# A change to a kernel

A Trainium2 kernel in raw Bass. Each change is traced through the code before it is run; then its result is given, and at the end why.

## The inputs

From the reference program:

~~~python
D_MODEL = 1024
BATCH = 1
SEQ = 256
DEPTH = 1
HEAD_DIM = 64
MIX_WIDTH = D_MODEL
A_HEADS = (MIX_WIDTH // 2) // HEAD_DIM
A_KV_HEADS = 2
B_HEADS = (MIX_WIDTH - A_HEADS * HEAD_DIM) // HEAD_DIM
B_KV_HEADS = 2
A_W = A_HEADS * HEAD_DIM
A_KV_W = A_KV_HEADS * HEAD_DIM
B_W = B_HEADS * HEAD_DIM
B_KV_W = B_KV_HEADS * HEAD_DIM
IN_WIDTH = A_W + 2 * A_KV_W + B_W + 2 * B_KV_W
Q_BLOCK = 128
WINDOW = 128
GRID_W = 64
ROPE_THETA = 10000.0
REL_BUCKETS = 32
REL_MAX_DIST = 128
N_GROUPS = 4
EXPERTS_PER_GROUP = 8
TOP_K = 2
D_EXPERT = D_MODEL // 2
EPS = 1e-6
NEG_INF = -1e30
kernel_name = "hymba_axial_window_hmoe_encoder"
_drawn_inputs = setup_inputs
def setup_inputs(seed: int = 0) -> dict:
    key = jax.random.key(seed)
    ks = jax.random.split(key, 20)
    L, D, F = DEPTH, D_MODEL, D_EXPERT
    G, E = N_GROUPS, EXPERTS_PER_GROUP
    nrm = lambda k, shape, scale: jax.random.normal(k, shape, jnp.float32) * scale
    return {
        "x": nrm(ks[0], (BATCH, SEQ, D), 1.0),
        "norm1_g": 1.0 + nrm(ks[1], (L, D), 0.02),
        "w_in": nrm(ks[2], (L, D, IN_WIDTH), D ** -0.5),
        "qn_g": 1.0 + nrm(ks[3], (L, HEAD_DIM), 0.02),
        "kn_g": 1.0 + nrm(ks[4], (L, HEAD_DIM), 0.02),
        "sink": nrm(ks[5], (L, B_HEADS), 0.5),
        "rel_bias": nrm(ks[6], (REL_BUCKETS, B_HEADS), 0.5),
        "gnorm_a": 1.0 + nrm(ks[7], (L, A_W), 0.02),
        "gnorm_b": 1.0 + nrm(ks[8], (L, B_W), 0.02),
        "w_o": nrm(ks[9], (L, MIX_WIDTH, D), MIX_WIDTH ** -0.5),
        "norm2_g": 1.0 + nrm(ks[10], (L, D), 0.02),
        "w_group": nrm(ks[11], (L, D, G), D ** -0.5),
        "b_group": nrm(ks[12], (L, G), 0.01),
        "w_expert": nrm(ks[13], (L, D, G * E), D ** -0.5),
        "b_expert": nrm(ks[14], (L, G * E), 0.01),
        "w_gate": nrm(ks[15], (L, G, E, D, F), D ** -0.5),
        "w_up": nrm(ks[16], (L, G, E, D, F), D ** -0.5),
        "w_down": nrm(ks[17], (L, G, E, F, D), F ** -0.5),
        "final_g": 1.0 + nrm(ks[18], (D,), 0.02),
    }
def setup_inputs(seed=0):
    import zlib
    import numpy as np
    out = dict(_drawn_inputs(seed))
    spreads = {}
    factors = {'kn_g': 4.1,
     'sink': 8.0,
     'gnorm_a': 9.588,
     'gnorm_b': 10.763,
     'b_group': 26.473,
     'b_expert': 34.55,
     'final_g': 8.332,
     'norm2_g': 4.556}
    for name, (base, spread) in spreads.items():
        noise = np.random.default_rng([zlib.crc32(name.encode()), seed]).standard_normal(out[name].shape)
        drawn = base * np.exp(spread * noise) if base else spread * noise
        out[name] = __import__('jax').numpy.asarray(drawn.astype(out[name].dtype))
    for name, factor in factors.items():
        out[name] = (out[name] * factor).astype(out[name].dtype)
    return out
~~~

## The kernel

This version passes the check below. Parts that the changes do not touch are left out, as marked.

~~~python
from contextlib import ExitStack
import numpy as np
import concourse.bass as bass
from concourse import mybir
F32 = mybir.dt.float32
I32 = mybir.dt.int32
BF16 = mybir.dt.bfloat16
ALU = mybir.AluOpType
ACT = mybir.ActivationFunctionType
AX_X = mybir.AxisListType.X
P = 128
D = 1024
S = 256
TT = S // P
HD = 64
KC = D // P
IN_W = 1536
WINDOW = 128
BUCKETS = 32
GRID_W = 64
GROUPS, PER_GROUP = 4, 8
EXPERTS = GROUPS * PER_GROUP
F = D // 2
FC = F // P
EPS = 1e-6
NEG = -1e30
CAP = 64
HALF_CAP = CAP // 2
SLOT = 4096
RING = 11
PIECES = FC
LAST_PIECES = ((0, 1), (2,), (3,))
FIXED = 4
WAYS = (2, 2, 4, 4, 2, 2, 4, 4, 4, 4)
UNITS = len(WAYS)
WIDE = 2 * WAYS.count(2)
assert sum(WAYS) == EXPERTS
C_ID, C_UP, C_ONE, C_IOTA = 0, 128, 256, 384
C_ORD = C_IOTA + CAP
C_TIE = C_ORD + 8
C_TIE_COL = C_TIE + EXPERTS
C_E_COL = C_TIE_COL + 1
C_ALL = C_E_COL + 1
def shape_constants():
# ... lines 45 to 49 left out
    half = HD // 2
    inv = np.float32(10000.0) ** (-np.arange(0, half, 2, dtype=np.float32) / np.float32(half))
    row = np.repeat(np.arange(S // GRID_W), GRID_W).astype(np.float32)[:, None] * inv
    col = np.tile(np.arange(GRID_W), S // GRID_W).astype(np.float32)[:, None] * inv
    ang = np.concatenate([row, row, col, col], -1).reshape(TT, P, HD).transpose(1, 0, 2)
    sign = np.tile(np.repeat(np.array([-1.0, 1.0], np.float32), half // 2), 2)
# ... lines 56 to 70 left out
def bcast(ap, axis, n):
    v = ap.unsqueeze(axis)
    shape = list(v.shape)
    shape[axis] = n
    return v.broadcast_to(shape)
def fill_slot(f):
    return f % RING
def fill_count(f):
    return f // RING + 1
def ways(u):
    return WAYS[u]
def first_place(u):
    return sum(WAYS[v] for v in range(u) if WAYS[v] == WAYS[u]) + (WIDE if WAYS[u] == 4 else 0)
def fill_at(u, m, a):
    return 3 * sum(WAYS[:u]) + ways(u) * m + a
FILLED_BY = {fill_at(u, m, a): (u, m) for u in range(UNITS) for m in range(3) for a in range(ways(u))}
def build_encoder(nc, x, x_cols, gain_cols, norm1_g, w_in, qn_g, kn_g, sink, rel_bias, gnorm_a, gnorm_b, w_o, norm2_g,
                  w_group, b_group, w_expert, b_expert, w_gate, w_up, w_down, final_g, consts, rope, onehot, out):
    bias_line = nc.dram_tensor("bias_line", [8, 4 * P], F32, kind="Internal").ap()
# ... lines 90 to 96 left out
    with ExitStack() as ctx:
        def sb(name, cols, dt=F32, parts=P):
            return ctx.enter_context(nc.sbuf_tensor(name, [parts, cols], dt))
        def sem(name):
            return ctx.enter_context(nc.semaphore(name))
# ... lines 102 to 139 left out
        hTr = region_x[:].rearrange("p (c t) -> p c t", c=KC)
        xgT = region_x[:, 0:1024].rearrange("p (c s) -> p c s", c=KC)
        y_slots = region_x[:, 1024:2048]
        qk = region_q[:].rearrange("p (t b d) -> p t b d", t=TT, b=20)
        mixT = region_q[:, 0:2048].rearrange("p (g t c k) -> p g t c k", g=2, t=TT, c=4)
        hT = region_q[:, 0:512].rearrange("p (c s) -> p c s", c=FC)
        act_sb = region_q[:, 512:1024]
        act_c = act_sb.rearrange("p (k c) -> p c k", c=FC)
        silu_sb = region_q[:, 1024:1536]
        pick = region_q[:, 1536:1792].rearrange("p (t s) -> p t s", t=TT)
        pick_w = region_q[:, 1792:2048].rearrange("p (t s) -> p t s", t=TT)
        place_w = region_q[:, 2048:2304]
        qkT = region_t[:].rearrange("p (b t) -> p b t", b=10)
        hn = region_t[:, 0:2048].rearrange("p (t c k) -> p t c k", t=TT, c=KC)
        zeros = region_t[:, 0:640]
        v_sb = region_v[:].rearrange("p (t h d) -> p t h d", t=TT, h=4)
# ... lines 156 to 163 left out
        gT = sb("gT", 24)
        router_w = region_t[:, 2048:2048 + KC * 36].rearrange("p (c n) -> p c n", c=KC)
        router_b = sb("router_b", 36)
        sink_b = sb("sink_b", 8)
# ... lines 168 to 187 left out
        HALVES = [(t, slice(512 * half, 512 * half + 512)) for t in range(TT) for half in range(2)]
        at = [0]
        def scratch(n):
            at[0] += n
            return region_q[:, at[0] - n:at[0]]
# ... lines 193 to 196 left out
        rest, hot1, hot2, tied, w_first, w_second = (scratch(TT * EXPERTS).rearrange("p (t g e) -> p t g e", t=TT, g=GROUPS)
                                                     for _ in range(6))
        chosen = scratch(TT * EXPERTS).rearrange("p (t e) -> p t e", t=TT)
        over_max = scratch(1)
        wide_e, wide_hot = scratch(1), scratch(EXPERTS)
        counts, cap_e, above_cap = scratch(EXPERTS), scratch(EXPERTS), scratch(EXPERTS)
        key_row, key_col, place = scratch(EXPERTS), scratch(1), scratch(1)
        key_above, place_hot = scratch(EXPERTS), scratch(EXPERTS)
        ranks_T = region_v[:, 0:2 * TT * P]
        sorted_rw = region_t[:, 2048 + KC * 36:2048 + KC * 36 + 2 * TT * EXPERTS].rearrange("p (w t e) -> p w t e", w=2, t=TT)
        rank_s, weight_s = sorted_rw[:, 0], sorted_rw[:, 1]
        assert at[0] <= 1024
        ps = [ctx.enter_context(nc.psum_tensor(f"bank{b}", [P, 512], F32)) for b in range(8)]
        GATE, UP, GD0, GD1, TR, PW, SC0, SC1 = range(8)
        consts_in, x_in, small_in, line_stored, bias_in, gain_in = map(sem, ("consts_in", "x_in", "small_in", "line_stored", "bias_in", "gain_in"))
        xT_in = [sem(f"xT_in{k}") for k in range(4)]
        x1_in, onehot_in, g2_in, final_g_in, router_in, router_w_in = map(sem, ("x1_in", "onehot_in", "g2_in", "final_g_in", "router_in", "router_w_in"))
        w_in_in = [sem(f"w_in_in{c}") for c in range(KC)]
        w_o_in = [sem(f"w_o_in{g}") for g in range(2)]
        rope_in_sem = sem("rope_in")
        gate_pieces, up_half, down_pieces, first_pieces_in = map(sem, ("gate_pieces", "up_half", "down_pieces", "first_pieces_in"))
        last_in = [sem(f"last_down_in{c}") for c in range(len(LAST_PIECES))]
        slot_in = [sem(f"slot_in{s}") for s in range(RING)]
        zeros_ready, line_ready, line_cut, line_masked = map(sem, ("zeros_ready", "line_ready", "line_cut", "line_masked"))
        xT_ready, ssx_ready, rstd1_ready = map(sem, ("xT_ready", "ssx_ready", "rstd1_ready"))
        qkv_done, qkv_cut, rope_tables, squared, ssq_ready, rq_ready, roped, k_roped = map(sem, ("qkv_done", "qkv_cut", "rope_tables", "squared", "ssq_ready", "rq_ready", "roped", "k_roped"))
        qk_turned, qkT_ready, scored, max_ready, sink_ready, probs_ready, sink_done = map(sem, ("qk_turned", "qkT_ready", "scored", "max_ready", "sink_ready", "probs_ready", "sink_done"))
        probs_turned, probsT_dve, probsT_act, weighted_v, o_ready = map(sem, ("probs_turned", "probsT_dve", "probsT_act", "weighted_v", "o_ready"))
        sso_ready, ro_ready, mix_turned, mixT_ready, projected, h_added = map(sem, ("sso_ready", "ro_ready", "mix_turned", "mixT_ready", "projected", "h_added"))
        ss2_ready, rstd2_ready, hn_ready, h_turned, hTr_act, hTr_dve, routed, gexp_ready, e2_ready, router_ready = map(
            sem, ("ss2_ready", "rstd2_ready", "hn_ready", "h_turned", "hTr_act", "hTr_dve", "routed", "gexp_ready", "e2_ready", "router_ready"))
        gexp_asked, e2_asked, chosen_ready, ranked, counted, flag_ready = map(sem, ("gexp_asked", "e2_asked", "chosen_ready", "ranked", "counted", "flag_ready"))
        k_squared, ssk_ready, hg_ready = map(sem, ("k_squared", "ssk_ready", "hg_ready"))
        dve_chain, pool_chain = sem("dve_chain"), sem("pool_chain")
        pick_ready, pick_w_ready, gathered, picks_turned, xg_act, xg_dve = map(
            sem, ("pick_ready", "pick_w_ready", "gathered", "picks_turned", "xg_act", "xg_dve"))
        gate_done, up_done, silu_done, act_done, act_turned, hT_ready = map(sem, ("gate_done", "up_done", "silu_done", "act_done", "act_turned", "hT_ready"))
        down_done, y_ready, y_second, place_ready, scattered, sc_free = map(
            sem, ("down_done", "y_ready", "y_second", "place_ready", "scattered", "sc_free"))
        ov_turned, ov_nT, ov_free, ov_in, ov_gu, ov_silu, ov_act, ov_act_turned, ov_hT, ov_y, ov_added = map(
            sem, ("ov_turned", "ov_nT", "ov_free", "ov_in", "ov_gu", "ov_silu", "ov_act", "ov_act_turned", "ov_hT", "ov_y", "ov_added"))
        ssf_ready, rstdf_ready, out_ready, stored = map(sem, ("ssf_ready", "rstdf_ready", "out_ready", "stored"))
        ordered = sem("ordered")
        ranks_turned, ranks_cut, places_ready, ranks_sorted, sorted_ready, order_ready = map(
            sem, ("ranks_turned", "ranks_cut", "places_ready", "ranks_sorted", "sorted_ready", "order_ready"))
        KV, QB, QA = range(3)
        STEPS = [(g, jg, qt) for g in (1, 0) for qt in range(TT) for jg in range(2)]
        block = ctx.enter_context(nc.Block())
        @block.sync
        def _(sp):
            sp.dma_start(gT[:], gain_cols).then_inc(gain_in, 16)
            for c in range(KC):
                if c < 4:
                    sp.dma_start(xT[:, 2 * c:2 * c + 2, :], x_cols[:, 2 * c:2 * c + 2, :]).then_inc(xT_in[c], 16)
                sp.dma_start(w_in_sb[:, c, :], w_in_c[c]).then_inc(w_in_in[c], 16)
                if c == 5:
                    for t, arrived in enumerate((x_in, x1_in)):
                        sp.dma_start(h[:, t, :], x_t[t]).then_inc(arrived, 16)
            sp.dma_start(cst[:], consts).then_inc(consts_in, 16)
            sp.dma_start(rope_in, rope).then_inc(rope_in_sem, 16)
            sp.wait_ge(bias_in, 16)
            sp.dma_start(w_o_sb[1], w_o_c[:, 4:8, :]).then_inc(w_o_in[1], 16)
            def load(u, m, a, expert):
                f = fill_at(u, m, a)
                s = fill_slot(f)
                src = (gate_e, up_e, down_e)[m]
                sp.dma_start(slots[s], src[bass.ds(expert, 1)].rearrange("a p n -> (a p) n")).then_inc(slot_in[s], 16)
            def wait_used(f):
                u, m = FILLED_BY[f - RING]
                sp.wait_ge((gate_done, up_done, down_done)[m], (u + 1) * (2 if m == 2 else 1))
            for a in range(2):
                load(0, 0, a, a)
# ... lines 269 to 280 left out
            load(1, 1, 0, 2)
            sp.wait_ge(weighted_v, 8)
            load(1, 1, 1, 3)
            sp.wait_ge(projected, 8)
            load(1, 2, 0, 2)
            def order_of(u):
                e0 = first_place(u)
                return [sp.value_load(expert_at[0:1, e0 + a:e0 + a + 1], min_val=0, max_val=EXPERTS - 1) for a in range(ways(u))]
            down_fill, gate_fill = fill_at(1, 2, 1), fill_at(2, 0, 0)
            down_slot, gate_slot = slots[fill_slot(down_fill)], slots[fill_slot(gate_fill)]
            sp.wait_ge(order_ready, 1)
            experts = order_of(2)
            for c in range(PIECES):
                if c < PIECES - 1:
                    sp.wait_ge(gate_pieces, c + 1)
                else:
                    sp.wait_ge(gate_done, 1)
                cols = slice(c * SLOT // PIECES, (c + 1) * SLOT // PIECES)
                sp.dma_start(down_slot[:, cols], down_e[3][:, cols]).then_inc(first_pieces_in if c < PIECES - 1 else slot_in[fill_slot(down_fill)], 16)
                sp.dma_start(gate_slot[:, cols], gate_e[bass.ds(experts[0], 1), :, cols].rearrange("a p n -> (a p) n")).then_inc(
                    first_pieces_in if c < PIECES - 1 else slot_in[fill_slot(gate_fill)], 16)
            def load_piece(u, m, a, k, pieces):
                f = fill_at(u, m, a)
                s = fill_slot(f)
                cols = slice(k * SLOT // pieces, (k + 1) * SLOT // pieces)
                src = (gate_e, up_e, down_e)[m]
                sp.dma_start(slots[s][:, cols], src[bass.ds(experts[a], 1), :, cols].rearrange("a p n -> (a p) n")).then_inc(
                    slot_in[s] if k == pieces - 1 else first_pieces_in, 16)
            for k in range(2):
                if k == 0:
                    sp.wait_ge(up_half, 1)
                else:
                    sp.wait_ge(up_done, 1)
                load_piece(2, 0, 1, k, 2)
                load_piece(2, 0, 2, k, 2)
            for k in range(FC):
                if k < FC - 1:
                    sp.wait_ge(down_pieces, k + 1)
                else:
                    sp.wait_ge(down_done, 2)
                load_piece(2, 0, 3, k, FC)
                load_piece(2, 1, 0, k, FC)
            for u in range(2, UNITS):
                if u > 2:
                    experts = order_of(u)
                for m in range(3 if u < UNITS - 1 else 2):
                    for a in range(ways(u)):
                        if fill_at(u, m, a) > fill_at(2, 1, 0):
                            wait_used(fill_at(u, m, a))
                            load(u, m, a, experts[a])
            for a in range(4):
                wait_used(fill_at(UNITS - 1, 2, a))
            for k, rows in enumerate(LAST_PIECES):
                cols = slice(rows[0] * D, (rows[-1] + 1) * D)
                for a in range(4):
                    sp.dma_start(slots[fill_slot(fill_at(UNITS - 1, 2, a))][:, cols],
                                 down_e[bass.ds(experts[a], 1), :, cols].rearrange("a p d -> (a p) d")).then_inc(last_in[k], 16)
            sp.wait_ge(flag_ready, 1)
            over = sp.value_load(over_flag[0:1, 0:1], min_val=0, max_val=1)
            with sp.If(over > 0):
                sp.wait_ge(down_done, 2 * UNITS)
                with sp.Fori(0, EXPERTS) as e:
                    sp.wait_ge(ov_free, e + 1)
                    sp.dma_start(slots[0], gate_e[bass.ds(e, 1)].rearrange("a p n -> (a p) n")).then_inc(ov_in, 16)
                    sp.dma_start(slots[1], up_e[bass.ds(e, 1)].rearrange("a p n -> (a p) n")).then_inc(ov_in, 16)
                    sp.dma_start(slots[2], down_e[bass.ds(e, 1)].rearrange("a p n -> (a p) n")).then_inc(ov_in, 16)
                sp.wait_ge(ov_in, 48 * EXPERTS)
            for k, (t, cols) in enumerate(HALVES):
                sp.wait_ge(out_ready, k + 1)
# ... lines 350 to 352 left out
        def _(pool):
            n = [0]
            def link(ins):
                n[0] += 1
                ins.then_inc(pool_chain, 1)
                pool.wait_ge(pool_chain, n[0])
            def rstd(dst, src, width, cols, ready):
                link(pool.tensor_scalar(dst, src, 1.0 / width, EPS, ALU.mult, ALU.add))
                pool.tensor_tensor(dst, dst, neg_half[:, 0:cols], ALU.pow).then_inc(ready, 1)
# ... lines 362 to 368 left out
            link(pool.tensor_tensor(rstd1, rstd1, neg_half[:, 0:2], ALU.pow))
            pool.tensor_scalar(rstd1_8, rstd1, HD ** -0.5, None, ALU.mult).then_inc(rstd1_ready, 1)
            pool.wait_ge(small_in, 16 * 2)
            pool.wait_ge(rope_in_sem, 16)
            link(pool.tensor_scalar(gains[:, 0, :], gains[:, 0, :], HD ** -0.5, None, ALU.mult))
            gv = gains.rearrange("p a (b u d) -> p (a b) u d", b=2, u=2)
            sv = gswap.rearrange("p a (b u d) -> p (a b) u d", b=2, u=2)
# ... lines 376 to 411 left out
            for t in range(TT):
                pool.wait_ge(h_added, 6 + 2 * t)
                pool.tensor_tensor(hn[:, t].rearrange("p c k -> p k c"), h[:, t, :].rearrange("p (k c) -> p k c", c=KC),
                                   g2b[:].rearrange("p (k c) -> p k c", c=KC), ALU.mult).then_inc(hg_ready, 1)
                pool.wait_ge(ss2_ready, t + 1)
                rstd(rstd2[:, t:t + 1], ss2[:, t:t + 1], D, 1, rstd2_ready)
# ... lines 418 to 424 left out
        def _(act):
# ... lines 426 to 440 left out
            for t, arrived in enumerate((x_in, x1_in)):
                act.wait_ge(arrived, 16)
                if t:
                    act.wait_ge(ssx_ready, 1)
                act.activation(junk, h[:, t, :], ACT.Square, accum_out=ssx[:, t:t + 1]).then_inc(ssx_ready, 1)
            act.wait_ge(rstd1_ready, 1)
            def cut(t, n, bank):
                r1, r8 = rstd1[:, t:t + 1], rstd1_8[:, t:t + 1]
                if n == KV:
# ... lines 450 to 482 left out
            def cut_probs(s):
                act.wait_ge(probs_turned, 2 * s + 2)
                if s >= 2:
                    act.wait_ge(weighted_v, s - 1)
                act.activation(probsT[:, s % 2, 1], ps[5][:].rearrange("p (l q) -> p l q", l=4), ACT.Copy).then_inc(probsT_act, 1)
            def square_o(g, t, k):
                act.wait_ge(o_ready, k)
                w = o_sb[:, t, 512 * g:512 * g + 512]
                if (g, t) != (1, 0):
                    act.wait_ge(sso_ready, 2 * (1 - g) + t)
                act.activation(o_junk, w, ACT.Square, accum_out=sso[:, g, t:t + 1]).then_inc(sso_ready, 1)
# ... lines 494 to 534 left out
            def gathered_out(i):
                act.wait_ge(gathered, 2 * i + 1)
                act.activation(xgT[:, 0:4, :], ps[GD0][:].rearrange("p (c s) -> p c s", c=4), ACT.Copy).then_inc(xg_act, 1)
            def silu(i):
                act.wait_ge(gate_done, i + 1)
                if i > 0:
                    act.wait_ge(act_done, i)
                act.activation(silu_sb, ps[GATE][:], ACT.Silu).then_inc(silu_done, 1)
            def down_out(i):
                act.wait_ge(scattered, 4 * i + 4)
                for half in range(2):
                    act.wait_ge(down_done, 2 * i + 1 + half)
                    act.activation(y_slots[:, 512 * half:512 * half + 512], ps[GD0 + half][:], ACT.Copy).then_inc(y_ready, 1)
            gathered_out(0)
            act.wait_ge(ranks_turned, 1)
# ... lines 550 to 555 left out
            act.wait_ge(scattered, 4 * UNITS)
            act.wait_ge(down_done, 2 * UNITS - 1)
            act.activation(y_slots[:, 0:512], ps[GD0][:], ACT.Copy).then_inc(y_ready, 1)
            act.wait_ge(flag_ready, 1)
# ... lines 560 to 570 left out
        def _(dve):
            n = [0]
            def link(ins):
                n[0] += 1
                ins.then_inc(dve_chain, 1)
                dve.wait_ge(dve_chain, n[0])
            dve.memset(zeros, 0.0).then_inc(zeros_ready, 1)
            dve.wait_ge(gain_in, 16)
            for c in range(KC):
                if c % 2 == 0:
                    dve.wait_ge(xT_in[c // 2], 16)
                dve.tensor_scalar(xT[:, c, :], xT[:, c, :], gT[:, c:c + 1], None, ALU.mult).then_inc(xT_ready, 1)
            dve.wait_ge(k_squared, 1)
            dve.tensor_reduce(ssk, k_tmp, AX_X, ALU.add).then_inc(ssk_ready, 1)
# ... lines 585 to 590 left out
            def maxima(s):
# ... lines 592 to 603 left out
                else:
                    dve.tensor_reduce(row_max[:, s, 0:2], ps[2 * (s % 2)][:].rearrange("p (l k) -> p l k", l=2), AX_X, ALU.max)
                    link(dve.tensor_reduce(row_max[:, s, 2:4], ps[2 * (s % 2) + 1][:].rearrange("p (l k) -> p l k", l=2), AX_X, ALU.max))
                dve.tensor_scalar(neg_max[:, s, :], row_max[:, s, :], -1.0, None, ALU.mult).then_inc(max_ready, 1)
                if g:
                    heads = sink_b[:].rearrange("p (a j) -> p a j", a=2)[:, :, 2 * jg:2 * jg + 2]
                    dve.tensor_tensor(sink_arg[:, s, :].rearrange("p (a j) -> p a j", a=2), heads,
                                      row_max[:, s, :].rearrange("p (a j) -> p a j", a=2), ALU.subtract).then_inc(sink_ready, 1)
            def cut_probs(s):
                dve.wait_ge(probs_turned, 2 * s + 1)
                if s >= 2:
                    dve.wait_ge(weighted_v, s - 1)
                dve.tensor_copy(probsT[:, s % 2, 0], ps[4][:].rearrange("p (l q) -> p l q", l=4)).then_inc(probsT_dve, 1)
            def outputs(s):
# ... lines 618 to 630 left out
                last.then_inc(o_ready, 1)
            def mix_out(g, t, k, bank=7):
                dve.wait_ge(mix_turned, k)
                dve.tensor_tensor(mixT[:, 1 - g, t], ps[bank][:].rearrange("p (c t) -> p c t", c=4),
                                  bcast(gT[:, 8 + 4 * g:12 + 4 * g], 2, P), ALU.mult).then_inc(mixT_ready, 1)
            def add_projection(g, t, half, k, bank):
                dve.wait_ge(projected, k)
                if g == 0:
                    dve.wait_ge(h_added, 4)
                part = h[:, t, 512 * half:512 * half + 512]
                dve.scalar_tensor_tensor(part, ps[bank][:], ro[:, g, t:t + 1], part, ALU.mult, ALU.add).then_inc(h_added, 1)
            def turn_out(k, t):
                dve.wait_ge(qk_turned, k)
                dve.tensor_copy(qkT[:, 0:4, t * P:(t + 1) * P], ps[7][:].rearrange("p (b t) -> p b t", b=4)).then_inc(qkT_ready, 1)
# ... lines 645 to 709 left out
            def mark(ins):
                n[0] += 1
                ins.then_inc(dve_chain, 1)
                return n[0]
            def after(k):
                dve.wait_ge(dve_chain, k)
# ... lines 716 to 772 left out
            link(dve.scalar_tensor_tensor(rank1, ps[1][:, 0:64].rearrange("p (t e) -> p t e", t=TT), 1.0, chosen,
                                          ALU.add, ALU.mult))
            def make_picks(ranks, e0, n_e):
                to = pick.rearrange("p t (a s) -> p t a s", a=n_e)
                rows = P // n_e
                dve.tensor_tensor(to, bcast(bcast(iota1[:, 0:rows], 1, n_e), 1, TT), bcast(ranks[:, :, bass.ds(e0, n_e)], 3, rows),
                                  ALU.is_equal).then_inc(pick_ready, 1)
            def weigh_picks(i, weights, e0, n_e):
                to = pick.rearrange("p t (a s) -> p t a s", a=n_e)
                to_w = pick_w.rearrange("p t (a s) -> p t a s", a=n_e)
                dve.wait_ge(pick_ready, i + 1)
                dve.tensor_tensor(to_w, to, bcast(weights[:, :, bass.ds(e0, n_e)], 3, P // n_e), ALU.mult).then_inc(pick_w_ready, 1)
            def gathered_out(i):
                dve.wait_ge(gathered, 2 * i + 2)
                dve.tensor_copy(xgT[:, 4:8, :], ps[GD1][:].rearrange("p (c s) -> p c s", c=4)).then_inc(xg_dve, 1)
            def hT_out(i):
                dve.wait_ge(act_turned, i + 1)
                dve.tensor_copy(hT, ps[TR][:].rearrange("p (c s) -> p c s", c=FC)).then_inc(hT_ready, 1)
            def product(i):
                dve.wait_ge(silu_done, i + 1)
                dve.wait_ge(up_done, i + 1)
                dve.tensor_tensor(act_sb, silu_sb, ps[UP][:], ALU.mult).then_inc(act_done, 1)
            def add_outputs(i):
                for k in range(4):
                    dve.wait_ge(scattered, 4 * i + k + 5)
                    part = h[:, k // 2, 512 * (k % 2):512 * (k % 2) + 512]
                    dve.tensor_tensor(part, part, ps[SC0 + k % 2][:], ALU.add).then_inc(sc_free, 1)
            def places_out(i):
                dve.wait_ge(picks_turned, i + 1)
                dve.wait_ge(scattered, 4 * i + 4)
                dve.tensor_copy(place_w, ps[PW][:, 0:256]).then_inc(place_ready, 1)
# ... lines 804 to 837 left out
            link(dve.tensor_reduce(over_max, above_cap, AX_X, ALU.max))
            dve.tensor_scalar(over_flag[0:1, 0:1], over_max[0:1, :], 0.0, None, ALU.is_gt).then_inc(flag_ready, 1)
            dve.wait_ge(flag_ready, 1)
            product(0)
            def unit_step(i):
                hT_out(i - 1)
                gathered_out(i)
                if i > 1:
                    add_outputs(i - 2)
                places_out(i - 1)
                dve.wait_ge(picks_turned, i + 1)
                make_picks(rank_s, first_place(i + 1), ways(i + 1))
                weigh_picks(i + 1, weight_s, first_place(i + 1), ways(i + 1))
                product(i)
# ... lines 852 to 861 left out
            dve.wait_ge(scattered, 4 * UNITS)
            dve.wait_ge(down_done, 2 * UNITS)
            dve.tensor_copy(y_slots[:, 512:1024], ps[GD1][:]).then_inc(y_second, 1)
            add_outputs(UNITS - 1)
            over = dve.value_load(over_flag[0:1, 0:1], min_val=0, max_val=1)
            with dve.If(over > 0):
# ... lines 868 to 875 left out
                with dve.Fori(0, EXPERTS) as e:
                    for t in range(TT):
# ... lines 878 to 880 left out
                        dve.wait_ge(ov_act_turned, e * TT + (t + 1))
                        dve.tensor_copy(hT, ps[2][:].rearrange("p (c s) -> p c s", c=FC)).then_inc(ov_hT, 1)
                        dve.wait_ge(ov_y, e * TT + (t + 1))
                        for half in range(2):
# ... lines 885 to 894 left out
        def _(pe):
            def multiply_zeros(n):
                for _ in range(n):
                    pe.matmul(ps[6][:], zeros[:, 0:P], zeros[:, P:P + 512], start=True, stop=True)
            pe.wait_ge(zeros_ready, 1)
            multiply_zeros(2)
            pe.wait_ge(onehot_in, 32)
            pe.matmul(ps[7][0:8, :], relb_sb, onehot_sb, start=True, stop=True).then_inc(line_ready, 1)
            multiply_zeros(2)
            def turn(dst, srcs, done):
                for k, src in enumerate(srcs):
                    last = pe.transpose(dst[:, k * P:k * P + src.shape[0]], src, ident[0:src.shape[0], 0:src.shape[0]])
                last.then_inc(done, 1)
            def qkv(t, n, c, bank):
                if n == KV:
                    cols = w_in_sb[:, c, 512:1536].rearrange("p (g w) -> p g w", w=256)[:, 0::3, :]
                else:
                    cols = w_in_sb[:, c, 768:1280] if n == QB else w_in_sb[:, c, 0:512]
                return pe.matmul(ps[bank][:], xT[:, c, t * P:(t + 1) * P], cols, start=(c == 0), stop=(c == KC - 1))
# ... lines 914 to 923 left out
            def global_q(t, chunks):
                for c in chunks:
                    last = qkv(t, QA, c, 7)
                if c == KC - 1:
                    last.then_inc(qkv_done, 1)
            def pair_cols(t, b):
                return qk[:, t, 2 * b:2 * b + 2, :].rearrange("p a d -> p (a d)")
            def scores(s):
# ... lines 932 to 938 left out
                if s >= 2:
                    pe.wait_ge(max_ready if STEPS[s - 2][0] else probs_ready, s - 1)
                for j in range(2):
                    for half in range(2):
# ... lines 943 to 947 left out
            def turn_probs(s):
                pe.wait_ge(probs_ready, s + 1)
                for kt in range(TT):
                    if s >= 1:
                        pe.wait_ge((probsT_dve, probsT_act)[kt], s)
                    for l in range(4):
                        last = pe.transpose(ps[4 + kt][:, l * P:(l + 1) * P], probs[:, s % 2, l, kt * P:(kt + 1) * P], ident)
                    last.then_inc(probs_turned, 1)
            def weigh_v(s):
                g, jg, qt = STEPS[s]
                pe.wait_ge(probsT_dve, s + 1)
                pe.wait_ge(probsT_act, s + 1)
                if s >= 1:
                    pe.wait_ge(o_ready, s)
                for l in range(4):
                    for kt in range(TT):
                        last = pe.matmul(ps[6][:, 65 * l:65 * l + 65], probsT[:, s % 2, kt, l, :],
                                         v_sb[:, kt, 2 * g + l // 2, :], start=(kt == 0), stop=(kt == TT - 1))
                last.then_inc(weighted_v, 1)
            def turn_mix(g, t, bank):
                pe.wait_ge(o_ready, 4 * (1 - g) + 2 * t + 2)
                turn(ps[bank], [o_sb[:, t, 512 * g + c * P:512 * g + (c + 1) * P] for c in range(4)], mix_turned)
            def project(g, t, half, bank):
                for c in range(4 * g, 4 * g + 4):
                    last = pe.matmul(ps[bank][:], mixT[:, 1 - g, t, c - 4 * g, :], w_o_sb[g][:, c - 4 * g, 512 * half:512 * half + 512],
                                     start=(c == 4 * g), stop=(c == 4 * g + 3))
                last.then_inc(projected, 1)
                return last
# ... lines 976 to 1034 left out
            def turn_h(t, b):
                pe.wait_ge(h_added, 5 + 2 * t + b)
                turn(ps[4 + 2 * t + b], [h[:, t, c * P:(c + 1) * P] for c in range(4 * b, 4 * b + 4)], h_turned)
            def router_logits(t, chunks):
                for c in chunks:
                    last = pe.matmul(ps[2][:, 36 * t:36 * t + 36], hTr[:, c, t * P:(t + 1) * P], router_w[:, c, :],
                                     start=(c == 0), stop=(c == KC - 1))
                return last
            turn_h(0, 0)
# ... lines 1044 to 1047 left out
            pe.wait_ge(router_ready, 1)
            router_logits(0, range(KC))
            turn_h(1, 1)
            pe.wait_ge(hTr_act, 3)
# ... lines 1052 to 1054 left out
            for _ in range(4):
                pe.matmul(ps[0][:, 0:448], ident, cst[:, 0:448], start=True, stop=True)
            pe.wait_ge(chosen_ready, 1)
            pe.matmul(ps[1][:, 0:32], upper, chosen[:, 0, :], start=True, stop=True)
            pe.matmul(ps[1][:, 32:64], upper, chosen[:, 1, :], start=True, stop=False)
            pe.matmul(ps[1][:, 32:64], ones, chosen[:, 0, :], start=False, stop=True).then_inc(ranked, 1)
            pe.matmul(ps[TR][:, 0:32], ones, chosen[:, 0, :], start=True, stop=False)
            pe.matmul(ps[TR][:, 0:32], ones, chosen[:, 1, :], start=False, stop=True)
            pe.matmul(ps[TR][0:EXPERTS, 32:33], chosen[:, 0, :], ones[:, 0:1], start=True, stop=False)
            pe.matmul(ps[TR][0:EXPERTS, 32:33], chosen[:, 1, :], ones[:, 0:1], start=False, stop=True).then_inc(counted, 1)
            def gather_half(i, b):
                if b == 0:
                    pe.wait_ge(pick_ready, i + 1)
                if i > 1:
                    pe.wait_ge(y_ready, 2 * i - 3 + b)
                for c in range(4):
                    for t in range(TT):
                        last = pe.matmul(ps[GD0 + b][:, c * P:(c + 1) * P], hn[:, t, 4 * b + c, :], pick[:, t, :],
                                         start=(t == 0), stop=(t == TT - 1))
                last.then_inc(gathered, 1)
            def turn_picks(i):
                pe.wait_ge(pick_w_ready, i + 1)
                if i > 0:
                    pe.wait_ge(place_ready, i)
                for t in range(TT):
                    last = pe.transpose(ps[PW][:, t * P:(t + 1) * P], pick_w[:, t, :], ident)
                last.then_inc(picks_turned, 1)
            def expert_rows(n_e, a):
                return slice(P // n_e * a, P // n_e * (a + 1))
            def landed(f):
                pe.wait_ge(slot_in[fill_slot(f)], 16 * fill_count(f))
            def products(i, n_e, f, bank, done, pieces=None, every=2):
                pe.wait_ge(xg_act, i + 1)
                pe.wait_ge(xg_dve, i + 1)
                for a in range(n_e):
                    landed(f + a)
                for c in range(KC):
                    for a in range(n_e):
                        rows = expert_rows(n_e, a)
                        last = pe.matmul(ps[bank][rows, :], xgT[:, c, rows], slots[fill_slot(f + a)][:, c * F:(c + 1) * F],
                                         start=(c == 0), stop=(c == KC - 1))
                    if pieces and (c + 1) % every == 0 and c < KC - 1:
                        last.then_inc(pieces, 1)
                last.then_inc(done, 1)
            def turn_act(i):
                pe.wait_ge(act_done, i + 1)
                for c in range(FC):
                    last = pe.transpose(ps[TR][:, c * P:(c + 1) * P], act_c[:, c, :], ident)
                last.then_inc(act_turned, 1)
            def down_chunk(n_e, f, half, c):
                for a in range(n_e):
                    rows = expert_rows(n_e, a)
                    last = pe.matmul(ps[GD0 + half][rows, :], hT[:, c, rows],
                                     slots[fill_slot(f + a)][:, c * D + 512 * half:c * D + 512 * half + 512],
                                     start=(c == 0), stop=(c == FC - 1))
                return last
            def down(i, n_e, f, after):
                pe.wait_ge(hT_ready, i + 1)
                for a in range(n_e):
                    landed(f + a)
                for half in range(2):
                    pe.wait_ge((xg_act, xg_dve)[half], after + 1)
                    for c in range(FC):
                        last = down_chunk(n_e, f, half, c)
                    last.then_inc(down_done, 1)
            def first_down():
                pe.wait_ge(hT_ready, 1)
                for a in range(2):
                    landed(fill_at(0, 2, a))
                pe.wait_ge(xg_act, 2)
                pe.wait_ge(xg_dve, 2)
                for c in range(FC):
                    for half in range(2):
                        last = down_chunk(2, fill_at(0, 2, 0), half, c)
                        if c == FC - 1:
                            last.then_inc(down_done, 1)
                    if c < FC - 1:
                        last.then_inc(down_pieces, 1)
            def scatter(i):
                pe.wait_ge(y_ready, 2 * i + (1 if i == UNITS - 1 else 2))
                pe.wait_ge(place_ready, i + 1)
                for k in range(4):
                    if i == UNITS - 1 and k == 1:
                        pe.wait_ge(y_second, 1)
                    pe.wait_ge(sc_free, 4 * i + k + 1)
                    last = pe.matmul(ps[SC0 + k % 2][:], place_w[:, (k // 2) * P:(k // 2 + 1) * P],
                                     y_slots[:, 512 * (k % 2):512 * (k % 2) + 512], start=True, stop=True)
                    last.then_inc(scattered, 1)
                return last
            pe.wait_ge(hn_ready, 2)
            gather_half(0, 0)
            gather_half(0, 1)
            pe.wait_ge(places_ready, 1)
            pe.matmul(ps[SC1][0:1, 128:128 + EXPERTS], expert_col, place_hot[0:EXPERTS], start=True, stop=True).then_inc(ordered, 1)
            turn_picks(0)
            for k in range(2 * TT):
                last = pe.transpose(ps[SC0][0:EXPERTS, k * P:(k + 1) * P], (rank1, weight)[k // TT][:, k % TT, :], ident)
            last.then_inc(ranks_turned, 1)
            products(0, 2, fill_at(0, 0, 0), GATE, gate_done, gate_pieces)
            pe.wait_ge(ranks_cut, 1)
            pe.wait_ge(order_ready, 1)
            pe.matmul(ps[SC1][:, 192:192 + EXPERTS], ones[0:EXPERTS], wide_hot[0:EXPERTS], start=True, stop=True)
            for k in range(2 * TT):
                last = pe.matmul(ps[SC1][:, EXPERTS * k:EXPERTS * (k + 1)], ranks_T[0:EXPERTS, k * P:(k + 1) * P],
                                 place_hot[0:EXPERTS], start=True, stop=True)
            last.then_inc(ranks_sorted, 1)
            products(0, 2, fill_at(0, 1, 0), UP, up_done, up_half, KC // 2)
            pe.nop().then_inc(scattered, 4)
            for i in range(1, UNITS):
                gather_half(i, 0)
                turn_act(i - 1)
                gather_half(i, 1)
                if i == 2:
                    pe.wait_ge(first_pieces_in, 16 * 2 * ((PIECES - 1) + 1 + (FC - 1)))
                if i == 1:
                    first_down()
                else:
                    down(i - 1, ways(i - 1), fill_at(i - 1, 2, 0), i)
                if i > 1:
                    scatter(i - 2)
                products(i, ways(i), fill_at(i, 0, 0), GATE, gate_done)
                turn_picks(i)
                if i == UNITS - 1:
                    scatter(i - 1)
                products(i, ways(i), fill_at(i, 1, 0), UP, up_done)
            turn_act(UNITS - 1)
            pe.wait_ge(hT_ready, UNITS)
            for k, rows in enumerate(LAST_PIECES):
                pe.wait_ge(last_in[k], 16 * 4)
                for c in rows:
                    for half in range(2):
                        last = down_chunk(4, fill_at(UNITS - 1, 2, 0), half, c)
                        if c == FC - 1:
                            last.then_inc(down_done, 1)
            scatter(UNITS - 1)
            pe.wait_ge(flag_ready, 1)
            over = pe.value_load(over_flag[0:1, 0:1], min_val=0, max_val=1)
            with pe.If(over > 0):
                ov_nT_sb = slots[3].rearrange("p (c t) -> p c t", c=16)
                for t in range(TT):
                    if t:
                        pe.wait_ge(ov_nT, t)
                    else:
                        pe.wait_ge(sc_free, 4 * UNITS + 2)
                    for b in range(2):
                        for c in range(4):
# ... lines 1201 to 1203 left out
                with pe.Fori(0, EXPERTS) as e:
                    pe.wait_ge(ov_in, e * 48 + 48)
                    for t in range(TT):
                        for bank in range(2):
                            for c in range(KC):
                                last = pe.matmul(ps[bank][:], ov_nT_sb[:, c, t * P:(t + 1) * P],
                                                 slots[bank][:, c * F:(c + 1) * F], start=(c == 0), stop=(c == KC - 1))
                        last.then_inc(ov_gu, 1)
                        pe.wait_ge(ov_act, e * TT + (t + 1))
                        for c in range(FC):
                            last = pe.transpose(ps[2][:, c * P:(c + 1) * P], act_c[:, c, :], ident)
                        last.then_inc(ov_act_turned, 1)
                        pe.wait_ge(ov_hT, e * TT + (t + 1))
                        for half in range(2):
                            for c in range(FC):
                                last = pe.matmul(ps[3 + half][:], hT[:, c, :],
                                                 slots[2][:, c * D + 512 * half:c * D + 512 * half + 512],
                                                 start=(c == 0), stop=(c == FC - 1))
                        last.then_inc(ov_y, 1)
                        pe.wait_ge(ov_added, e * TT + (t + 1))
                    pe.nop().then_inc(ov_free, 1)
            pe.nop()
_INS = ["x", "norm1_g", "w_in", "qn_g", "kn_g", "sink", "rel_bias", "gnorm_a", "gnorm_b", "w_o", "norm2_g",
        "w_group", "b_group", "w_expert", "b_expert", "w_gate", "w_up", "w_down", "final_g"]
def kernel(**inputs):
# ... lines 1229 to 1231 left out
    from concourse.bass_utils import run_bass_kernel_spmd as _run
    nc = _bacc.Bacc("TRN2", target_bir_lowering=False, num_devices=1, dynamic_dma_scratch_size=1024)
    arrays, args = {}, []
    consts, rope, onehot = shape_constants()
    x_cols = inputs["x"][0].reshape(S, KC, P).transpose(2, 1, 0)
    gain_cols = _np.concatenate([inputs[n][0].reshape(-1, P).T for n in ("norm1_g", "gnorm_a", "gnorm_b", "norm2_g")], 1)
    every = [("x", inputs["x"]), ("x_cols", x_cols), ("gain_cols", gain_cols)]
    every += [(n, inputs[n]) for n in _INS[1:]] + [("consts", consts), ("rope", rope), ("onehot", onehot)]
    for name, value in every:
        a = _np.ascontiguousarray(value)
        arrays[f"in_{name}_dram"] = a
        args.append(nc.dram_tensor(f"in_{name}_dram", a.shape, _mybir.dt.from_np(a.dtype), kind="ExternalInput").ap())
    out = nc.dram_tensor("out_dram", (1, S, D), F32, kind="ExternalOutput").ap()
# ... lines 1245 to 1248 left out
~~~

## The check

Each version is built for the chip and then run in the instruction-level simulator with its race detector on. The run must end, and the outputs must be finite and agree with the reference within bounds. A version can fail by a data race, a semaphore race, a deadlock, NaN or inf, wrong values, a read of memory that it has not written, or a refusal by the build. The simulator fills memory that was never written with NaN and refuses most reads of bytes that still belong to an earlier tile. The race detector takes semaphore waits and drains, with what follows from them, as order. Queue order serves between TensorE's matmuls and transposes, except in the row-tile case below; on another engine it does not order a compute instruction's write after an earlier compute instruction's read, whatever the distance. It also counts as data races, when nothing orders them, two engines on one PSUM bank and 32-partition quadrant, reads included; two matmuls from different row tiles of one tiling mode into one bank and quadrant; and two Pool instructions in which different Q7 cores both read or both write the same 16 partitions, the cores being counted from each operand's start partition. A wait on an engine's compute instruction covers its earlier compute instructions. Most reads of SBUF or PSUM bytes last written under another tensor's name are refused, padding included.

## Change 1, to the kernel above

~~~diff
--- before.py
+++ after.py
@@ -320,12 +320,33 @@
                     sp.wait_ge(down_done, 2)
                 load_piece(2, 0, 3, k, FC)
                 load_piece(2, 1, 0, k, FC)
+            for k in range(2):
+                if k == 0:
+                    sp.wait_ge(gate_pieces, PIECES)
+                else:
+                    sp.wait_ge(gate_done, 2)
+                load_piece(2, 1, 1, k, 2)
+                load_piece(2, 1, 2, k, 2)
+            for k in range(2):
+                if k == 0:
+                    sp.wait_ge(up_half, 2)
+                else:
+                    sp.wait_ge(up_done, 2)
+                load_piece(2, 1, 3, k, 2)
+                load_piece(2, 2, 0, k, 2)
+            for k in range(2):
+                if k == 0:
+                    sp.wait_ge(down_pieces, FC)
+                else:
+                    sp.wait_ge(down_done, 4)
+                load_piece(2, 2, 1, k, 2)
+                load_piece(2, 2, 2, k, 2)
             for u in range(2, UNITS):
                 if u > 2:
                     experts = order_of(u)
                 for m in range(3 if u < UNITS - 1 else 2):
                     for a in range(ways(u)):
-                        if fill_at(u, m, a) > fill_at(2, 1, 0):
+                        if fill_at(u, m, a) > fill_at(2, 2, 2):
                             wait_used(fill_at(u, m, a))
                             load(u, m, a, experts[a])
             for a in range(4):
@@ -1083,7 +1104,7 @@
                 return slice(P // n_e * a, P // n_e * (a + 1))
             def landed(f):
                 pe.wait_ge(slot_in[fill_slot(f)], 16 * fill_count(f))
-            def products(i, n_e, f, bank, done, pieces=None, every=2):
+            def products(i, n_e, f, bank, done, pieces=None, every=2, picks=False):
                 pe.wait_ge(xg_act, i + 1)
                 pe.wait_ge(xg_dve, i + 1)
                 for a in range(n_e):
@@ -1095,6 +1116,8 @@
                                          start=(c == 0), stop=(c == KC - 1))
                     if pieces and (c + 1) % every == 0 and c < KC - 1:
                         last.then_inc(pieces, 1)
+                    if picks and c == KC // 2 - 1:
+                        turn_picks(i)
                 last.then_inc(done, 1)
             def turn_act(i):
                 pe.wait_ge(act_done, i + 1)
@@ -1117,18 +1140,18 @@
                     for c in range(FC):
                         last = down_chunk(n_e, f, half, c)
                     last.then_inc(down_done, 1)
-            def first_down():
-                pe.wait_ge(hT_ready, 1)
+            def early_down(i, every):
+                pe.wait_ge(hT_ready, i + 1)
                 for a in range(2):
-                    landed(fill_at(0, 2, a))
-                pe.wait_ge(xg_act, 2)
-                pe.wait_ge(xg_dve, 2)
+                    landed(fill_at(i, 2, a))
+                pe.wait_ge(xg_act, i + 2)
+                pe.wait_ge(xg_dve, i + 2)
                 for c in range(FC):
                     for half in range(2):
-                        last = down_chunk(2, fill_at(0, 2, 0), half, c)
+                        last = down_chunk(2, fill_at(i, 2, 0), half, c)
                         if c == FC - 1:
                             last.then_inc(down_done, 1)
-                    if c < FC - 1:
+                    if (c + 1) % every == 0 and c < FC - 1:
                         last.then_inc(down_pieces, 1)
             def scatter(i):
                 pe.wait_ge(y_ready, 2 * i + (1 if i == UNITS - 1 else 2))
@@ -1166,17 +1189,28 @@
                 gather_half(i, 1)
                 if i == 2:
                     pe.wait_ge(first_pieces_in, 16 * 2 * ((PIECES - 1) + 1 + (FC - 1)))
+                if i == 3:
+                    pe.wait_ge(first_pieces_in, 16 * 2 * ((PIECES - 1) + 1 + (FC - 1) + 3))
                 if i == 1:
-                    first_down()
+                    early_down(0, 1)
+                elif i == 2:
+                    early_down(1, 2)
                 else:
                     down(i - 1, ways(i - 1), fill_at(i - 1, 2, 0), i)
+                if i == 1:
+                    products(i, ways(i), fill_at(i, 0, 0), GATE, gate_done, gate_pieces, KC // 2)
+                else:
+                    products(i, ways(i), fill_at(i, 0, 0), GATE, gate_done)
                 if i > 1:
                     scatter(i - 2)
-                products(i, ways(i), fill_at(i, 0, 0), GATE, gate_done)
-                turn_picks(i)
                 if i == UNITS - 1:
                     scatter(i - 1)
-                products(i, ways(i), fill_at(i, 1, 0), UP, up_done)
+                if i == 2:
+                    pe.wait_ge(first_pieces_in, 16 * 2 * ((PIECES - 1) + 1 + (FC - 1) + 2))
+                if i == 1:
+                    products(i, ways(i), fill_at(i, 1, 0), UP, up_done, up_half, KC // 2, picks=True)
+                else:
+                    products(i, ways(i), fill_at(i, 1, 0), UP, up_done, picks=True)
             turn_act(UNITS - 1)
             pe.wait_ge(hT_ready, UNITS)
             for k, rows in enumerate(LAST_PIECES):
~~~

### Trace

1. Hunks in order.
- SP queue: three loops add half-slot loads of fills (2,1,1), (2,1,2), then (2,1,3), (2,2,0), then (2,2,1), (2,2,2). They wait on `gate_pieces`/`gate_done`, `up_half`/`up_done` and `down_pieces`/`down_done`, and increment `first_pieces_in` and `slot_in`.
- SP queue: the general loop now skips fills up to `fill_at(2, 2, 2)`.
- `products` gains `picks`, which calls `turn_picks(i)` after c=3 (bank PW).
- `first_down` becomes `early_down(i, every)`, touching GD0, GD1, `down_done` and `down_pieces`.
- PE main loop: new `first_pieces_in` waits at i=2 and i=3, `scatter(i - 2)` moved behind the gate products, `turn_picks(i)` moved into the up products, and piece counts for unit 1.

2. Fill numbers. Unit 0 holds 0-5, unit 1 holds 6-11, unit 2 holds 12-23. With RING 11, 17 and 18 go to slots 6 and 7 (old fills 6, 7: unit 1 gate). 19 and 20 go to slots 8 and 9 (old 8, 9: unit 1 up). 21 goes to slot 10 and 22 to slot 0 (old 10, 11: unit 1 down). Each loop waits on the right product kind. The skip limit is 22, so fill 23 is next, through `wait_used`, which asks `gate_done` 3.

3. Do the piece counts free the right bytes? `gate_pieces` gets 3 from unit 0 (c=1,3,5) and 1 from unit 1 (c=3, every=4), so 4 = PIECES. Gate chunks 0-3 are columns 0-2047, exactly half k=0. `up_half` gets 1 and then 1, so 2. `down_pieces` gets 3 from unit 0 and 1 from unit 1 (c=1, every=2), so 4 = FC; down chunks 0 and 1 are columns 0-2047. `down_done` reaches 4 after both halves of unit 1. By the Trainium skill, matmuls complete in program order, so each increment covers the earlier reads. No overwrite of live weights arises.

4. Slot counts: only the last piece increments `slot_in`. Fill 17 is the second of slot 6 (32) and fill 22 the third of slot 0 (48), matching `fill_count`. The first pieces increment `first_pieces_in` alone.

5. Total of `first_pieces_in`. The old part is 6 pieces of fills 11 and 12, 2 of 13 and 14, and 6 of 15 and 16: 14 DMAs, 224. The new loops add two k=0 pieces each: 256, 288, 320. The waits are 224 (i=2, before the down products), 288 (i=2, before up) and 320 (i=3). All totals are reachable: fills 17-20 need only unit 1's gate and up, and 21 and 22 need `early_down(1)`, which precedes the 320 wait.

6. Is the 224 wait still met only by the 14 old DMAs? Previously 224 was the semaphore's whole total, so it could pass only with all 14 landed. Now SP issues the first halves of 17 and 18 after `sp.wait_ge(gate_pieces, PIECES)`, met in the middle of PE's unit 1 gate products, and those of 19 and 20 after `up_half` 2, in unit 1's up products. Both come before PE reaches `if i == 2: pe.wait_ge(first_pieces_in, ...)`. So up to four new DMAs, 64 increments, can be in flight or landed by then.

7. Does anything order the 14 old completions before the new issues? SP never waits on `first_pieces_in` or `slot_in`. PE's i=1 work calls `landed` only for fills 4, 5, 6, 7, 8 and 9, none of them split into pieces. The last old pieces, of fills 15 and 16, are issued on `down_pieces` in `early_down(0)`, right before the unit 1 gate products that release 17. Nothing in between observes their landing. Being on one SP queue does not help: the Trainium skill says completion is not FIFO per issuing engine, and that two in-flight DMAs sharing a semaphore let a wait pass before the earlier one has landed.

8. Consequence: 224 can be reached by, say, 13 old pieces plus one half of fill 17. PE would then go on past the wait without its having proved all 14 old pieces. The 288 wait has the same shape: halves of 21 and 22 are issued after `down_pieces` 4 in `early_down(1)`, ahead of that wait, while halves of 17-20 may be outstanding. Only 320, the new total, is unambiguous. The tail of the passing code keeps one semaphore per piece group, `last_in[k]`, each waited at its full 64.

9. Does the moved `turn_picks` lock up? It waits `place_ready` i, from `places_out(i - 1)`, which needs `scattered` 4i. The nop gives 4 and `scatter(i - 2)` brings it to 4i, issued before the up products. DVE's `product(i)` comes after its wait on `picks_turned` i+1, which is met midway through up. It closes. The transposes go to PW while the open accumulation is in UP, a different bank, so `has_written` is not disturbed.

10. Does the moved scatter lock up? `scatter(i - 2)` needs `y_ready` 2i-2 and `place_ready` i-1, both from the earlier trip. At i=9 `scatter(8)` now precedes `turn_picks(9)`. It needs `place_ready` 9, from `places_out(8)`, which asks `picks_turned` 9, given by unit 8, and `scattered` 36, given by `scatter(7)`. DVE's tail is left out, but `places_out(9)` itself asks `scattered` 40, so its wait on `picks_turned` 10 is no new obstacle to `scatter(8)`.

11. `early_down(1, 2)` at i=2: it waits `hT_ready` 2 and `xg_act`/`xg_dve` 3, so both GD banks have been read out by the gather copies. It interleaves two banks, GD0 and GD1, each with its own start. ACT's `down_out(1)` follows on `down_done` 3 and 4. This is sound.

12. Weighing: slot choice, piece counts, banks and liveness hold. The fault is the shared DMA semaphore with intermediate waits at 224 and 288, which later unordered DMAs can satisfy. The earliest is the 224 wait at i=2, on every schedule an increment not ordered with the wait. The forecast is a semaphore race; the remaining chance of a pass lies in a detector that treats one queue's DMAs as ordered.

Verdict before the run: it fails with a semaphore race (chance of passing: 14 in 100).

### Result

The version failed with a semaphore race.

~~~text
SemaphoreRace: PE (I-2375) waits for semaphore $130 first_pieces_in >= 224, which can be met by SP (I-128) (incremented it to 16), SP (I-133) (incremented it to 32), SP (I-135) (incremented it to 48), SP (I-140) (incremented it to 64), SP (I-142) (incremented it to 80), SP (I-147) (incremented it to 96), SP (I-160) (incremented it to 112), SP (I-165) (incremented it to 128), SP (I-182) (incremented it to 144), SP (I-183) (incremented it to 160), SP (I-189) (incremented it to 176), SP (I-190) (incremented it to 192), SP (I-196) (incremented it to 208), SP (I-197) (incremented it to 224) and also by SP (I-142) (incremented it to 80), SP (I-147) (incremented it to 96), SP (I-160) (incremented it to 112), SP (I-165) (incremented it to 128), SP (I-182) (incremented it to 144), SP (I-183) (incremented it to 160), SP (I-189) (incremented it to 176), SP (I-190) (incremented it to 192), SP (I-196
~~~

## Trying a fix

Steps 6 to 8 found it: PE's 224 wait on `first_pieces_in` can omit SP I-128 to I-140; the alternative list is cut after I-196. The 288 wait repeats the slip. Each waited group gets its own semaphore here: fills 17-20 total 64, fills 21-22 total 32.

~~~diff
--- before.py
+++ after.py
@@ -216,4 +216,5 @@
         rope_in_sem = sem("rope_in")
         gate_pieces, up_half, down_pieces, first_pieces_in = map(sem, ("gate_pieces", "up_half", "down_pieces", "first_pieces_in"))
+        up_pieces_in, late_pieces_in = map(sem, ("up_pieces_in", "late_pieces_in"))
         last_in = [sem(f"last_down_in{c}") for c in range(len(LAST_PIECES))]
         slot_in = [sem(f"slot_in{s}") for s in range(RING)]
@@ -300,5 +301,5 @@
                 sp.dma_start(gate_slot[:, cols], gate_e[bass.ds(experts[0], 1), :, cols].rearrange("a p n -> (a p) n")).then_inc(
                     first_pieces_in if c < PIECES - 1 else slot_in[fill_slot(gate_fill)], 16)
-            def load_piece(u, m, a, k, pieces):
+            def load_piece(u, m, a, k, pieces, early=first_pieces_in):
                 f = fill_at(u, m, a)
                 s = fill_slot(f)
@@ -306,5 +307,5 @@
                 src = (gate_e, up_e, down_e)[m]
                 sp.dma_start(slots[s][:, cols], src[bass.ds(experts[a], 1), :, cols].rearrange("a p n -> (a p) n")).then_inc(
-                    slot_in[s] if k == pieces - 1 else first_pieces_in, 16)
+                    slot_in[s] if k == pieces - 1 else early, 16)
             for k in range(2):
                 if k == 0:
@@ -326,6 +327,6 @@
                 else:
                     sp.wait_ge(gate_done, 2)
-                load_piece(2, 1, 1, k, 2)
-                load_piece(2, 1, 2, k, 2)
+                load_piece(2, 1, 1, k, 2, up_pieces_in)
+                load_piece(2, 1, 2, k, 2, up_pieces_in)
             for k in range(2):
                 if k == 0:
@@ -333,6 +334,6 @@
                 else:
                     sp.wait_ge(up_done, 2)
-                load_piece(2, 1, 3, k, 2)
-                load_piece(2, 2, 0, k, 2)
+                load_piece(2, 1, 3, k, 2, up_pieces_in)
+                load_piece(2, 2, 0, k, 2, up_pieces_in)
             for k in range(2):
                 if k == 0:
@@ -340,6 +341,6 @@
                 else:
                     sp.wait_ge(down_done, 4)
-                load_piece(2, 2, 1, k, 2)
-                load_piece(2, 2, 2, k, 2)
+                load_piece(2, 2, 1, k, 2, late_pieces_in)
+                load_piece(2, 2, 2, k, 2, late_pieces_in)
             for u in range(2, UNITS):
                 if u > 2:
@@ -1191,5 +1192,5 @@
                     pe.wait_ge(first_pieces_in, 16 * 2 * ((PIECES - 1) + 1 + (FC - 1)))
                 if i == 3:
-                    pe.wait_ge(first_pieces_in, 16 * 2 * ((PIECES - 1) + 1 + (FC - 1) + 3))
+                    pe.wait_ge(late_pieces_in, 16 * 2)
                 if i == 1:
                     early_down(0, 1)
@@ -1207,5 +1208,5 @@
                     scatter(i - 1)
                 if i == 2:
-                    pe.wait_ge(first_pieces_in, 16 * 2 * ((PIECES - 1) + 1 + (FC - 1) + 2))
+                    pe.wait_ge(up_pieces_in, 16 * 2 * 2)
                 if i == 1:
                     products(i, ways(i), fill_at(i, 1, 0), UP, up_done, up_half, KC // 2, picks=True)
~~~

Each wait now asks its semaphore's full total: 224, 64 and 32, so no later DMA can stand in for a missing piece. The order of issue is unchanged, and the pieces for 64 and 32 are released by PE work ahead of those waits. Two more semaphores are allocated; by the printed declarations they should fit. A fault the first message hid, likely around the moved picks and the left-out DVE tail, is the main risk. Chance of passing: 88 in 100.

The patched version passed the check.

The run confirms that three semaphores, waited at their full totals of 224, 64 and 32, remove the race; the patched version was not run on a chip. This cures the fault and gives up no part of the change. The 64 wait asks for fill 20's first half before unit 2's up products, which do not read it, as the 288 wait did. That half could count on `late_pieces_in` instead.

## Why change 1 failed

A count proves which DMAs landed only if no DMA outside the counted ones can add to it before the wait passes, unless its increment is ordered after the counted ones. Before the change, the wait asked for the semaphore's whole total. The Trainium skill's DMA page supplies the ground: completion is not FIFO per issuing engine, and stale data was observed on trn2, in one test program, where two DMAs in flight shared a semaphore. After the change the first halves of fills 17 to 20 can add to the count before the 224 wait, so the wait no longer proves that the 14 older pieces have landed.

The trace in hindsight. The forecast was right. Steps 6 and 7 decided it, and they hold. The result settles step 12's doubt for this wait: the detector does not take the increments of one queue's DMAs on one semaphore as ordered. Step 8's second ambiguous wait, at 288, is not in the printed message; the patched version replaces it by a wait for the full 64 on a semaphore of its own. Steps 9 to 11 are supported by the patched version, which keeps the moved `turn_picks`, the moved scatter and `early_down` and passes. Step 10 rested partly on the left-out DVE tail.

To carry over. When new DMAs are added to a semaphore that already has a wait, check whether that wait's value is still the full total of everything issued by then; if a later DMA can add to the count before the wait passes, and its increment is not ordered after the increments that the wait counts, the count no longer proves which data landed.
